# A change to a kernel

A Trainium2 kernel in raw Bass. Each change is traced through the code before it is run; then its result is given, and at the end why.

## The inputs

From the reference program:

~~~python
D_MODEL = 1024
BATCH = 1
SEQ = 256
DEPTH = 1
DEC_BATCH = 8
DEC_SEQ = 8
PAST_LEN = 2048
PAGE_SIZE = 128
N_BRANCH = 4
BRANCH_W = D_MODEL // 4
POOL_WINDOWS = (2, 4, 8, 16)
POOL_GROUPS = len(POOL_WINDOWS)
POOL_GW = BRANCH_W // POOL_GROUPS
POOL_HIST = max(POOL_WINDOWS) - 1
CONF_WIDTH = 31
CONF_HIST = CONF_WIDTH - 1
SCONV_WIDTH = 3
SCONV_HIST = SCONV_WIDTH - 1
CHUNK = 128
SGU_HEADS = 4
SGU_HW = BRANCH_W // SGU_HEADS
N_GROUPS = 4
EXPERTS_PER_GROUP = 8
N_EXPERTS = N_GROUPS * EXPERTS_PER_GROUP
TOP_K = 2
D_EXPERT = D_MODEL // 4
RMS_EPS = 1e-6
LN_EPS = 1e-5
COLS = (BRANCH_W, 2 * BRANCH_W, 3 * BRANCH_W, 2 * BRANCH_W, N_BRANCH * D_MODEL)
IN_COLS = sum(COLS)
SPLITS = [sum(COLS[:i + 1]) for i in range(len(COLS) - 1)]
kernel_name = 'hybrid_pool_conv_sgu_hmoe_step'
~~~

The reference program's inputs, by name, type and shape:

~~~text
x_prompt: float32 [1, 256, 1024]
x_sample: float32 [8, 8, 1024]
state_pool: float32 [1, 8, 15, 256]
state_conv: float32 [1, 8, 30, 256]
state_sconv: float32 [1, 8, 2, 256]
norm1_g: float32 [1, 1024]
w_in: float32 [1, 1024, 6144]
pool_w: float32 [1, 4, 64, 64]
pool_scale: float32 [1, 256]
conf_dw: float32 [1, 31, 256]
conf_dw_b: float32 [1, 256]
conf_ln_g: float32 [1, 256]
conf_ln_b: float32 [1, 256]
sconv_w: float32 [1, 3, 256]
sgu_ln_g: float32 [1, 256]
sgu_ln_b: float32 [1, 256]
sgu_ws: float32 [1, 4, 128, 128]
sgu_b: float32 [1, 4, 128]
w_branch: float32 [1, 4, 256, 1024]
w_out: float32 [1, 1024, 1024]
norm2_g: float32 [1, 1024]
router_g: float32 [1, 1024, 4]
router_g_b: float32 [1, 4]
router_e: float32 [1, 1024, 32]
router_e_b: float32 [1, 32]
w_gate: float32 [1, 32, 1024, 256]
w_up: float32 [1, 32, 1024, 256]
w_down: float32 [1, 32, 256, 1024]
final_g: float32 [1024]
~~~

## The kernel

This version passes the check below. Parts that the changes do not touch are left out, as marked.

~~~python
from contextlib import ExitStack
import concourse.bass as bass
from concourse import mybir
F32 = mybir.dt.float32
F32R = mybir.dt.float32r
I32 = mybir.dt.int32
ALU = mybir.AluOpType
ACT = mybir.ActivationFunctionType
AX_X = mybir.AxisListType.X
P = 128
D = 1024
KT = D // P
# ... lines 13 to 15 left out
TILES = ((0, 128), (128, 128), (256, 64))
NT = len(TILES)
# ... lines 18 to 24 left out
NE = NG * EG
PAIRS = NE // 2
QE = 4
QUADS = NE // QE
F = 256
FK = F // P
CAP = 64
QS = QE * CAP
CH = 256
N_PROJ = 2048 // CH
N_GATE = NBR * D // CH
N_OUT = D // CH
# ... lines 37 to 40 left out
RMS_EPS, LN_EPS = 1e-6, 1e-5
# ... lines 42 to 47 left out
def build(nc, a, o):
    ctx = ExitStack()
    sems = {}
    def sb(name, shape, dt=F32, stack=ctx):
        return stack.enter_context(nc.sbuf_tensor(name, shape, dt))
    def sem(name):
        if name not in sems:
            sems[name] = ctx.enter_context(nc.semaphore(name))
        return sems[name]
# ... lines 57 to 64 left out
    tail_dram = nc.dram_tensor("state_tail_rows", (3, NSM, BW), F32).ap()
    x_tok = sb("x_tok", [P, NT, D])
    ident = sb("ident", [P, P])
# ... lines 68 to 74 stand in the diff
    rw = sb("rw", [P, KT, NG + NE])
    rb = sb("rb", [P, NG + NE])
    ss = sb("ss", [P, NT])
    ssc = sb("ssc", [P, NT, N_OUT])
    ms = sb("ms", [P, NT])
    root = sb("root", [P, NT])
# ... lines 81 to 87 stand in the diff
        return sb(name, shape, dt, mixer)
    xh = pa("xh", [P, KT, T], F32R)
    xl = pa("xl", [P, KT, T], F32R)
    proj = pa("proj", [P, 16, T])
    merged = pa("merged", [P, KT, T])
    g1b = pa("g1b", [P, D])
    prm_rows = pa("prm_rows", [NPRM, BW])
    pool_rows = pa("pool_rows", [NB * HP, BW])
    conv_rows = pa("conv_rows", [NB * HC // 2, 2, BW])
    sconv_rows = pa("sconv_rows", [NB * HS, BW])
    ws_rows = pa("ws_rows", [P, 4, P])
    invc = pa("invc", [P, CT, NPR])
    pext = pa("pext", [P, CT, EP])
    prm = pa("prm", [P, CT, NPRM])
    wsT = pa("wsT", [P, 4, P])
    wsS = pa("wsS", [NSM, 4, NSM])
    bS = pa("bS", [P, CT, P])
    pw = pa("pw", [P, CT, P])
    cext = pa("cext", [P, CT, EC])
    zext = pa("zext", [P, CT, ES])
    cacc = pa("cacc", [P, CT, T])
    vn = pa("vn", [P, CT, T])
    sqb = pa("sqb", [P, CT, T])
    lnr = pa("lnr", [P, T])
    v_tok = pa("v_tok", [P, NT, BW])
    tail_sb = pa("tail_sb", [TAIL, 3, BW])
    sig = [pa(f"sig{q}", [P, T]) for q in range(2)]
    prod = [pa(f"prod{q}", [P, T]) for q in range(2)]
    brh = pa("brh", [P, NBR * CT, T], F32R)
    brl = pa("brl", [P, NBR * CT, T], F32R)
# ... lines 118 to 123 stand in the diff
    merged_flat = merged[:, :, :].rearrange("p k t -> p (k t)")
    sum2 = merged_flat[:, 0:CT * EP].rearrange("p (c e) -> p c e", c=CT)
    sum4 = merged_flat[:, CT * EP:2 * CT * EP].rearrange("p (c e) -> p c e", c=CT)
# ... lines 127 to 130 left out
    def pb(name, shape, dt=F32):
        return sb(name, shape, dt, moe)
    with nc.sbuf_tensor("xn2", [P, NT, D], F32) as xn2:
        pass
    yh = pb("yh", [P, 2, D], F32R)
    yl = pb("yl", [P, 2, D], F32R)
    xn2T = pb("xn2T", [P, KT, T])
    xnh = pb("xnh", [P, NT, D], F32R)
    xnl = pb("xnl", [P, 2, D], F32R)
# ... lines 140 to 155 left out
    pos = pb("pos", [P, NT, NE])
    over = pb("over", [P, NT, NE])
# ... lines 158 to 171 left out
    sg = [pb(f"sg{s}", [P, F]) for s in range(2)]
    hh = [pb(f"hh{s}", [P, F]) for s in range(2)]
    hhT = [pb(f"hhT{s}", [P, FK, P]) for s in range(2)]
# ... lines 175 to 180 stand in the diff
    w_out3 = a["w_out"][0].rearrange("(k p) n -> p k n", p=P)
    w_br3 = a["w_branch"][0].rearrange("b (k p) n -> p (b k) n", p=P)
    x_rows = [a["x_prompt"][0, 0:128, :], a["x_prompt"][0, 128:256, :],
              a["x_sample"].rearrange("b s d -> (b s) d")]
    y_rows = [o["y_prompt"][0, 0:128, :], o["y_prompt"][0, 128:256, :],
# ... lines 186 to 188 left out
    w_down4 = a["w_down"][0].rearrange("e (p k) d -> e p k d", k=FK)
# ... lines 190 to 203 left out
    BACK = [(t, half) for half in range(2) for t in range(NT)]
# ... lines 205 to 210 left out
    def _(sp):
        for t, (_, n) in enumerate(TILES):
            sp.dma_start(x_tok[0:n, t, :], x_rows[t]).then_inc(x_in[t], 16)
            if t == 0:
                sp.dma_start(g1b[:, :], a["norm1_g"][0:1, :].to_broadcast([P, D])).then_inc(sem("g1_in"), 16)
        def load_plain(c):
            src, n0 = (w_in3, c * CH) if c < N_PROJ else (w_out3, (c - FIRST_OUT) * CH)
            sp.dma_start(raw[c % 2][:, 0:KT, :], src[:, :, n0:n0 + CH]).then_inc(raw_in[c % 2], 16)
# ... lines 219 to 234 left out
        for h in range(4):
            q = 64 * (h % 2)
            sp.dma_start(bS[q:q + 64, h // 2, :],
                         a["sgu_b"][0, h:h + 1, :].to_broadcast([64, P])).then_inc(small, 16)
# ... lines 239 to 242 left out
        for c in range(2, N_PROJ):
            sp.wait_ge(sem("lo_done"), 2 * (c - 1))
            load_plain(c)
            if c == 3:
                s2 = sem("small2_in")
                sp.dma_start(g2b[:, :], a["norm2_g"][0:1, :].to_broadcast([P, D])).then_inc(s2, 16)
                sp.dma_start(gfb[:, :], a["final_g"].rearrange("(u d) -> u d", u=1).to_broadcast([P, D])).then_inc(s2, 16)
                sp.dma_start(rg[:, :, :], a["router_g"][0].rearrange("(p k) g -> p k g", k=KT)).then_inc(s2, 16)
                sp.dma_start(re[:, :, :], a["router_e"][0].rearrange("(p k) g -> p k g", k=KT)).then_inc(s2, 16)
                sp.dma_start(rb[:, 0:NG], a["router_g_b"][0:1, :].to_broadcast([P, NG])).then_inc(s2, 16)
                sp.dma_start(rb[:, NG:NG + NE], a["router_e_b"][0:1, :].to_broadcast([P, NE])).then_inc(s2, 16)
                sp.dma_start(o["pool_s"][0, :, 0:HP - NS, :],
                             a["state_pool"][0, :, NS:HP, :]).then_inc(sem("out_dma"), 16)
                sp.dma_start(o["conv_s"][0, :, 0:HC - NS, :],
                             a["state_conv"][0, :, NS:HC, :]).then_inc(sem("out_dma"), 16)
        def load_branch(i, branch):
            for m in range(4):
                q = m % 2
                sp.wait_ge(sem("lo_done"), i * 8 + 2 * (N_PROJ + m - 1))
                sp.dma_start(raw[q][:, 0:KT, :],
                             w_in3[:, :, bass.ds(branch * D + (N_PROJ + m) * CH, CH)]).then_inc(raw_in[q], 16)
                sp.dma_start(raw[q][:, KT:KT + CT, :],
                             w_br3[:, bass.ds(branch * CT, CT), m * CH:(m + 1) * CH]).then_inc(wbr_in[q], 16)
# ... lines 266 to 269 left out
        for c in range(FIRST_OUT, FIRST_OUT + N_OUT):
            sp.wait_ge(sem("lo_done"), 2 * (c - 1))
            load_plain(c)
            if c == FIRST_OUT:
                sp.wait_ge(sem("v_tok_done"), 2)
                sp.dma_start(o["sguv_p"][0, 0], v_tok[:, 1, :]).then_inc(sem("out_dma"), 16)
                sp.dma_start(o["sguv_s"][0].rearrange("b s c -> (b s) c"),
                             v_tok[0:NSM, 2, :]).then_inc(sem("out_dma"), 16)
                sp.wait_ge(sem("tail_done"), 2)
                sp.dma_start(o["pool_p"][0, 0], tail_sb[32 - HP:32, 0, :]).then_inc(sem("out_dma"), 16)
                sp.dma_start(o["conv_p"][0, 0], tail_sb[32 - HC:32, 1, :]).then_inc(sem("out_dma"), 16)
                sp.dma_start(o["sconv_p"][0, 0], tail_sb[32 - HS:32, 2, :]).then_inc(sem("out_dma"), 16)
# ... lines 282 to 288 left out
        def load_down(p, s):
            for j in range(2):
                sp.dma_start(wd[s][j][:, :, :], w_down4[p * 2 + j]).then_inc(sem(f"wd_in{s}"), 16)
        sp.wait_ge(sem("mg_lo"), 4)
        sp.wait_ge(sem("out_dma"), 16 * 7)
        sp.wait_ge(sem("tail_out"), 16)
        sp.wait_ge(sem("wsS_in"), 16 * NB)
        load_pair(0, 0)
        sp.wait_ge(sem("wo_mm"), NT * N_OUT)
# ... lines 298 to 303 stand in the diff
                     tail_dram[1].rearrange("(b s) c -> b s c", b=NB)).then_inc(sem("out_dma"), 16)
        sp.dma_start(o["sconv_s"][0],
                     tail_dram[2].rearrange("(b s) c -> b s c", b=NB)[:, NS - HS:NS, :]).then_inc(sem("out_dma"), 16)
        def load_quad(i):
            sp.wait_ge(sem("gu_mm"), i * 2 + 1)
            load_pair(i * 2 + 2, 0)
            if not (isinstance(i, int) and i == 0):
                sp.wait_ge(sem("dn_mm"), i * 2)
                load_down(i * 2 + 1, 1)
            sp.wait_ge(sem("gu_mm"), i * 2 + 2)
            if isinstance(i, int) and i == QUADS - 2:
# ... lines 315 to 321 stand in the diff
        with sp.Fori(1, QUADS - 2) as i:
            load_quad(i)
        load_quad(QUADS - 2)
# ... lines 325 to 328 left out
        with sp.If(flag > 0):
            with sp.Fori(0, NE) as e:
                sp.wait_ge(sem("ov_free"), e + 1)
                sp.dma_start(wgu[0][0][:, 0, :, :], w_gate4[e]).then_inc(sem("ov_in"), 16)
# ... lines 333 to 347 stand in the diff
        pool.wait_ge(const, 2)
        g.affine_select(out=ident[:, :], in_=ident[:, :], compare_op=ALU.not_equal, fill=1.0, base=0,
# ... lines 350 to 362 left out
        def lo(c, q, kn):
            for h, rows in enumerate((slice(0, KH), slice(KH, kn))):
# ... lines 365 to 372 left out
        with pool.Fori(1, N_PROJ // 2) as i:
# ... lines 374 to 380 left out
        with pool.Fori(0, N_GATE // 2) as i:
            for q in range(2):
                lo(i * 2 + (N_PROJ + q), q, KT + CT)
        with pool.Fori(0, N_OUT // 2) as i:
            for q in range(2):
                lo(i * 2 + (FIRST_OUT + q), q, KT)
        pool.wait_ge(sem("wo_mm"), 1)
# ... lines 388 to 392 left out
               allow_small_or_imprecise_dtypes=True)
        g.memset(lgt[:, :, :], 0.0).then_inc(sem("moe_const"), 1)
# ... lines 395 to 403 stand in the diff
            n = TILES[t][1]
            pe.wait_ge(sem("xs_done"), t + 1)
            for m in range(4):
                k = 4 * h + m
                last = tr(banks[u][:, m * P:m * P + n], xs[0:n, t, k * P:(k + 1) * P], ident[0:n, 0:n])
            last.then_inc(sem("xT_mm"), 1)
        def prepare():
            pe.wait_ge(sem("small_in"), 16 * N_SMALL)
            pe.wait_ge(sem("ws_masked"), 1)
            for ct in range(CT):
                cs = slice(ct * P, (ct + 1) * P)
                n = NB * HP
                tr(banks[6][:, ct * n:(ct + 1) * n], pool_rows[:, cs], ident[0:n, 0:n])
                tr(banks[6][:, 240 + ct * 16:256 + ct * 16], sconv_rows[:, cs], ident[0:16, 0:16])
                last = tr(banks[6][:, 272 + ct * NPRM:272 + (ct + 1) * NPRM], prm_rows[:, cs], ident[0:NPRM, 0:NPRM])
            last.then_inc(sem("prep_mm"), 1)
            n = NB * HC // 2
            for h in range(2):
                for ct in range(CT):
                    last = tr(banks[7][:, (2 * h + ct) * n:(2 * h + ct + 1) * n],
                              conv_rows[:, h, ct * P:(ct + 1) * P], ident[0:n, 0:n])
# ... lines 425 to 428 left out
        def split_product(out, wq, k0, kn, cols, mh, ml, m0, half=None):
            for k in range(kn):
                if k == KH and half is not None:
                    pe.wait_ge(sem("lo_done"), half)
# ... lines 433 to 506 left out
        def gate_tile(i, j, extra=None):
# ... lines 508 to 511 left out
            if isinstance(i, int) and g < 4:
# ... lines 513 to 519 left out
            if not (isinstance(i, int) and g < 2):
# ... lines 521 to 529 left out
            gate_tile(0, j, beside_a.get(j))
        for j in range(8):
            gate_tile(1, j, beside_c.get(j))
# ... lines 533 to 545 stand in the diff
                    pe.wait_ge(sem("lo_done"), 2 * (FIRST_OUT + c) + k // KH + 1)
                mh, ml = brh[:, k, t0:t0 + n], brl[:, k, t0:t0 + n]
# ... lines 548 to 554 stand in the diff
            for h in range(2):
                for m in range(4):
                    last = tr(NORM_BANK[2 * t + h][:, m * P:m * P + n], xn2[0:n, t, 4 * h + m:D:KT], ident[0:n, 0:n])
                last.then_inc(sem("n2T_mm"), 1)
        def logits(t):
            t0, n = TILES[t]
            pe.wait_ge(sem("n2T_act"), t + 1)
            pe.wait_ge(sem("n2T_dve"), t + 1)
            if t == 0:
                pe.wait_ge(sem("rw_done"), 1)
            for k in range(KT):
# ... lines 566 to 572 stand in the diff
        out_tile(N_OUT - 1, 1)
        pe.wait_ge(sem("wo_add"), NT * (N_OUT - 1))
        pe.wait_ge(sem("tail_done"), 2)
        norm_rows(0)
        out_tile(N_OUT - 1, 2)
        norm_rows(1)
        logits(0)
# ... lines 580 to 585 stand in the diff
            for u in range(t + 1):
                last = mm(banks[6][:, t * NE:(t + 1) * NE], (before if u == t else ones)[:, :], both[:, u, :],
                          start=(u == 0), stop=(u == t))
        last.then_inc(sem("cum_mm"), 1)
        def rows_in(i):
            pe.wait_ge(sem("g_built"), i + 1)
            for u in range(4):
                if not (isinstance(i, int) and i == 0):
                    if u == 0:
                        pe.wait_ge(sem("xg_done"), i * 4)
                    elif u == 3:
                        pe.wait_ge(sem("xg_done"), i * 4 + 1)
                elif u == 3:
                    pe.wait_ge(sem("xg_done"), 1)
                for j in range(2):
                    k = 2 * u + j
                    out = ring[IN_BANK[u]][:, j * QS:(j + 1) * QS]
                    for t, rows in ((0, xnh), (0, xnl), (1, xnh), (1, xnl), (2, xnh)):
                        last = mm(out, rows[:, t, k:D:KT], onehot[:, t, :, :].rearrange("p e c -> p (e c)"),
# ... lines 605 to 615 left out
        def gate_up(p, s, i):
            pe.wait_ge(sem("xg_done"), i * 4 + 4)
            pe.wait_ge(sem(f"wgu_in{s}"), i * 64 + 64)
            if not (isinstance(p, int) and p < 2):
                pe.wait_ge(sem("h_done"), p - 1)
            for k in range(KT):
                for j in range(2):
                    q = 64 * j
                    last = mm(psG[s][q:q + 64, :].rearrange("p (w f) -> p w f", w=2),
# ... lines 625 to 627 left out
        def turn_hidden(p, s, i):
            pe.wait_ge(sem("h_done"), p + 1)
            pe.wait_ge(sem("cw_ev"), i + 1)
            if not (isinstance(p, int) and p == 0):
                pe.wait_ge(sem("hte_done"), p)
            for k in range(FK):
                last = tr(psT[:, k * P:(k + 1) * P], hh[s][:, k:F:FK], ident[:, :])
# ... lines 635 to 641 stand in the diff
                for k in range(FK):
# ... lines 643 to 649 stand in the diff
            last.then_inc(sem("dn_mm"), 1)
        def back(i, after):
            pe.wait_ge(sem("yl_done"), i * 4 + 4)
            pe.wait_ge(sem("st_ev"), i * 2 + 2)
            for u, (t, half) in enumerate(BACK):
                t0, n = TILES[t]
                if u >= 3:
                    pe.wait_ge(sem("sc_add"), i * 6 + (u - 2))
                elif after == "rows":
                    pe.wait_ge(sem("xg_done"), i * 4 + (10 + u))
                out = ring[BACK_BANK[u]][0:n, :]
                for m in range(2):
                    for y, first in ((yh, True), (yl, False)):
                        last = mm(out, slot_tok[:, m, t0:t0 + n], y[:, m, half * 512:(half + 1) * 512],
                                  start=(m == 0 and first), stop=(m == 1 and not first))
                last.then_inc(sem("sc_mm"), 1)
        def turn_slots(i):
            pe.wait_ge(sem("gs_built"), i + 1)
            for m in range(2):
                if isinstance(i, int) and i == 0:
# ... lines 670 to 677 left out
        def quad(i):
            first, end = isinstance(i, int) and i == 0, isinstance(i, int) and i == QUADS - 1
            if not first:
                turn_hidden(i * 2 - 1, 1, i)
            gate_up(i * 2, 0, i)
            if not first:
                down(i * 2 - 1, 1, i - 1)
            if not end:
                gate_up(i * 2 + 1, 1, i)
                turn_hidden(i * 2, 0, i)
                rows_in(i + 1)
                pe.wait_ge(sem("hte_done"), i * 2 + 1)
                weights_in(i + 1)
            else:
                turn_hidden(i * 2, 0, i)
            if not first:
                back(i - 1, None if end else "rows")
            if first:
                pe.wait_ge(sem("flag_ready"), 1)
            if end:
                turn_slots(i)
            down(i * 2, 0, i)
            if end:
                gate_up(i * 2 + 1, 1, i)
            if not end:
                turn_slots(i)
        pe.wait_ge(sem("xn_lo"), 2)
        pe.wait_ge(sem("xn_lo_s"), 1)
        rows_in(0)
        weights_in(0)
# ... lines 708 to 714 stand in the diff
        flag = pe.value_load(flag_i[0:1, 0:1], min_val=0, max_val=2 * T)
        with pe.If(flag > 0):
            pe.wait_ge(sem("ov_free"), 1)
            with pe.Fori(0, NE) as e:
                pe.wait_ge(sem("ov_in"), e * 48 + 48)
                for t, (t0, n) in enumerate(TILES):
                    pe.wait_ge(sem("ov_acc"), e * NT + (t + 1))
                    for k in range(KT):
                        last = mm(psG[0][0:n, :].rearrange("p (w f) -> p w f", w=2), xn2T[:, k, t0:t0 + n],
# ... lines 724 to 726 left out
                    for k in range(FK):
                        last = tr(psT[:, k * P:(k + 1) * P], hh[0][:, k:F:FK], ident[:, :])
                    last.then_inc(sem("ov_ht"), 1)
                    pe.wait_ge(sem("ov_hte"), e * NT + (t + 1))
                    for half in range(2):
                        for k in range(FK):
                            last = mm(psY[half][0:n, :], hhT[0][:, k, 0:n],
                                      wd[0][0][:, k, half * 512:(half + 1) * 512],
                                      start=(k == 0), stop=(k == FK - 1))
                    last.then_inc(sem("ov_dn"), 1)
            pe.wait_ge(sem("ov_free"), NE + 1)
        def back_part(u, m):
            t, half = BACK[u]
# ... lines 740 to 745 left out
        pe.wait_ge(sem("st_ev"), QUADS * 2)
        pe.wait_ge(sem("sc_add"), 6 * (QUADS - 1))
# ... lines 748 to 756 left out
    def _(act):
        f = nc.scalar.activation
        def load_table(n, func):
            f(unread[:, n:n + 1], epsb[:, :], func)
        act.wait_ge(sem("const_done"), 1)
        load_table(0, ACT.Sqrt)
        for t, (_, n) in enumerate(TILES):
# ... lines 764 to 766 left out
            f(junk[0:n, :], x_tok[0:n, t, :], ACT.Square, accum_out=ss[0:n, t:t + 1]).then_inc(sem("x_sq"), 1)
            act.wait_ge(sem("x_ms"), t + 1)
            f(root[:, t:t + 1], ms[:, t:t + 1], ACT.Sqrt).then_inc(sem("x_root"), 1)
        def hi(c, q, kn):
            act.wait_ge(raw_in[q], (c - q) // 2 * 16 + 16 if isinstance(c, int) else c * 8 + (16 - 8 * q))
# ... lines 772 to 774 left out
            for rows in (slice(0, KH), slice(KH, kn)):
                f(wh[q][:, rows, :], raw[q][:, rows, :], ACT.Copy).then_inc(sem("hi_done"), 1)
        def rows_high(t):
            t0, n = TILES[t]
            for h in range(2):
                u = 2 * t + h
                act.wait_ge(sem("xT_mm"), u + 1)
                f(xh[:, 4 * h:4 * h + 4, t0:t0 + n],
                  banks[u][:, :].rearrange("p (k c) -> p k c", c=P)[:, :, 0:n], ACT.Copy).then_inc(sem("xT_hi"), 1)
# ... lines 784 to 791 left out
        for c in range(N_PROJ):
            for tl in (2 * c, 2 * c + 1):
                act.wait_ge(sem("pj_mm"), tl + 1)
                f(proj[:, tl, :], banks[tl % 4][:, 0:T], FUNC.get(tl, ACT.Copy)).then_inc(sem("pj_ev"), 1)
# ... lines 796 to 816 left out
        def norm_rows_out(t):
            t0, n = TILES[t]
            act.wait_ge(sem("n2T_mm"), 2 * t + 1)
            f(xn2T[:, 0:4, t0:t0 + n], NORM_BANK[2 * t][:, :].rearrange("p (k c) -> p k c", c=P)[:, :, 0:n],
              ACT.Copy).then_inc(sem("n2T_act"), 1)
# ... lines 822 to 824 left out
        def sqrt(n):
# ... lines 826 to 828 left out
            f(lnr[:, :], banks[7][:, 0:T], ACT.Sqrt, bias=epsb[:, 0:1]).then_inc(sem("ln_root"), 1)
        def br_high(n, src):
            act.wait_ge(sem("br_val"), n)
            f(brh[:, n * CT:(n + 1) * CT, :], src, ACT.Copy).then_inc(sem("br_hi"), 1)
# ... lines 833 to 860 left out
        with act.Fori(2, NBR - 1) as i:
# ... lines 862 to 865 left out
        def merged_high(n):
            act.wait_ge(sem("mg_add"), 26 + 2 * n)
# ... lines 868 to 878 stand in the diff
            act.wait_ge(sem("wo_add"), NT * c + t + 1)
            if c or t:
                act.wait_ge(sem("n2_sq"), NT * c + t)
            f(sq_out[0:n, :], x_tok[0:n, t, c * CH:(c + 1) * CH], ACT.Square,
              accum_out=ssc[0:n, t, c:c + 1]).then_inc(sem("n2_sq"), 1)
        for c in range(N_OUT - 1):
# ... lines 885 to 888 left out
        for t in range(NT):
            part_square(N_OUT - 1, t)
            act.wait_ge(sem("n2_ms"), t + 1)
            f(root[:, t:t + 1], ms[:, t:t + 1], ACT.Sqrt).then_inc(sem("n2_root"), 1)
# ... lines 893 to 895 left out
        for t in (2, 0, 1):
            n = TILES[t][1]
            f(xnh[0:n, t, :], xn2[0:n, t, :], ACT.Copy).then_inc(sem("xn_hi"), 1)
# ... lines 899 to 902 left out
        def rows_out(i):
            for u in range(4):
                act.wait_ge(sem("ga_mm"), i * 4 + (u + 1))
                f(xgT[:, 2 * u:2 * u + 2, :], ring[IN_BANK[u]][:, :].rearrange("p (k c) -> p k c", k=2),
                  ACT.Copy).then_inc(sem("xg_done"), 1)
        def silu(p, s):
            act.wait_ge(sem("gu_mm"), p + 1)
            if not (isinstance(p, int) and p < 2):
                act.wait_ge(sem("h_done"), p - 1)
            f(sg[s][:, :], psG[s][:, 0:F], ACT.Silu).then_inc(sem("sg_done"), 1)
        def y_high(p, s):
            for half in range(2):
                if isinstance(p, int) and p == PAIRS - 1 and half == 0:
                    act.wait_ge(sem("dn_first"), 1)
                elif half == 0 or (isinstance(p, int) and p == PAIRS - 1):
                    act.wait_ge(sem("dn_mm"), p + 1)
                f(yh[:, s, half * 512:(half + 1) * 512], psY[half][:, :], ACT.Copy).then_inc(sem("yh_done"), 1)
        def slots_out(i):
            for m in range(2):
                act.wait_ge(sem("st_mm"), i * 2 + (m + 1))
                f(slot_tok[:, m, :], ring[TURN_BANK[m]][:, 0:T], ACT.Copy).then_inc(sem("st_ev"), 1)
        def quad(i):
            first, end = isinstance(i, int) and i == 0, isinstance(i, int) and i == QUADS - 1
            silu(i * 2, 0)
            if not first:
                y_high(i * 2 - 1, 1)
            if end:
# ... lines 930 to 936 stand in the diff
        rows_out(0)
        act.wait_ge(sem("xn_lo"), 2)
        act.wait_ge(sem("xn_lo_s"), 1)
        quad(0)
        with act.Fori(1, QUADS - 1) as i:
            quad(i)
        quad(QUADS - 1)
        act.wait_ge(sem("flag_ready"), 1)
        flag = act.value_load(flag_i[0:1, 0:1], min_val=0, max_val=2 * T)
        with act.If(flag > 0):
            with act.Fori(0, NE) as e:
                for t, (_, n) in enumerate(TILES):
# ... lines 949 to 955 stand in the diff
            if u:
# ... lines 957 to 965 stand in the diff
        own = Steps(dve, "dve_step")
        def scale(t, sums, name):
            v.tensor_scalar(ms[:, t:t + 1], sums, 1.0 / D, RMS_EPS, ALU.mult, ALU.add).then_inc(sem(name + "_ms"), 1)
            dve.wait_ge(sem(name + "_root"), t + 1)
            own.step(v.reciprocal(rstd[:, t:t + 1], root[:, t:t + 1]))
            own.last()
        for t, (_, n) in enumerate(TILES):
            dve.wait_ge(sem("x_sq"), t + 1)
            scale(t, ss[:, t:t + 1], "x")
            if t == 0:
                dve.wait_ge(sem("g1_in"), 16)
            v.scalar_tensor_tensor(xs[0:n, t, :], x_tok[0:n, t, :], rstd[0:n, t:t + 1], g1b[0:n, :],
                                   ALU.mult, ALU.mult).then_inc(sem("xs_done"), 1)
        for u in range(2 * NT):
            t, h = u // 2, u % 2
            t0, n = TILES[t]
# ... lines 982 to 986 left out
        for n, w in enumerate(WINDOWS):
# ... lines 988 to 1042 left out
        for ct, part in conv_parts:
            v.tensor_scalar(acc_view(cacc, ct, part), tap_view(cext, LC, HC, ct, part, 0),
                            prm[:, ct, PRM["dw"]:PRM["dw"] + 1], prm[:, ct, PRM["dwb"]:PRM["dwb"] + 1],
                            ALU.mult, ALU.add).then_inc(conv, 1)
        def tap(k):
            for n, (ct, part) in enumerate(conv_parts):
                dve.wait_ge(conv, k * 4 + (n - 3))
                acc = acc_view(cacc, ct, part)
                v.scalar_tensor_tensor(acc, tap_view(cext, LC, HC, ct, part, k), prm[:, ct, bass.ds(k, 1)], acc,
                                       ALU.mult, ALU.add).then_inc(conv, 1)
# ... lines 1053 to 1063 left out
        def merge(i, j):
# ... lines 1065 to 1069 left out
            v.tensor_tensor(prod[j % 2][:, :], sig[j % 2][:, :], banks[4 + j % 2][:, 0:T], ALU.mult).then_inc(sem("gp_done"), 1)
# ... lines 1071 to 1073 left out
            v.tensor_tensor(merged[:, j, :], merged[:, j, :], prod[j % 2][:, :], ALU.add).then_inc(sem("mg_add"), 1)
# ... lines 1075 to 1077 left out
        def normalise(n, x, g, b, done):
# ... lines 1079 to 1087 left out
            last.then_inc(sem(done), 1)
# ... lines 1089 to 1096 left out
        v.tensor_tensor(proj[:, 8:10, :], proj[:, 8:10, :], proj[:, 10:12, :], ALU.mult).then_inc(sem("z_done"), 1)
# ... lines 1098 to 1113 left out
        v.tensor_tensor(proj[:, 10:12, :], proj[:, 10:12, :], proj[:, 6:8, :], ALU.mult).then_inc(sem("br_val"), 1)
# ... lines 1115 to 1125 left out
        for ct in range(CT):
# ... lines 1127 to 1129 left out
            v.tensor_tensor(proj[:, 14 + ct, NPR:T].rearrange("p (b s) -> p b s", b=NB),
                            banks[6 + ct][:, NPR:T].rearrange("p (b s) -> p b s", b=NB),
                            bS[:, ct, 0:NS].unsqueeze(1).to_broadcast([P, NB, NS]), ALU.add).then_inc(sem("mix_read"), 1)
        dve.wait_ge(sem("mix_read"), 2)
        v.tensor_tensor(proj[:, 12:14, :], proj[:, 12:14, :], proj[:, 14:16, :], ALU.mult).then_inc(sem("br_val"), 1)
# ... lines 1135 to 1150 left out
        v.tensor_tensor(cacc[:, :, :], cacc[:, :, :], sqb[:, :, :], ALU.mult).then_inc(sem("br_val"), 1)
# ... lines 1152 to 1174 left out
        for c in range(N_OUT):
            for t, (_, n) in enumerate(TILES):
                dve.wait_ge(sem("wo_mm"), NT * c + t + 1)
                xc = x_tok[0:n, t, c * CH:(c + 1) * CH]
                v.tensor_tensor(xc, xc, banks[3 * (c % 2) + t][0:n, 0:CH], ALU.add).then_inc(sem("wo_add"), 1)
                if c == N_OUT - 1:
# ... lines 1181 to 1186 left out
                    v.scalar_tensor_tensor(xn2[0:n, t, :], x_tok[0:n, t, :], rstd[0:n, t:t + 1], g2b[0:n, :],
                                           ALU.mult, ALU.mult).then_inc(sem("n2_done"), 1)
# ... lines 1189 to 1193 left out
        def op(ins):
            own.step(ins)
            own.last()
# ... lines 1197 to 1215 left out
        for w in range(2):
# ... lines 1217 to 1221 left out
            if w == 0:
                op(v.scalar_tensor_tensor(lem[:, :, :], oh[0][:, :, :], -1.0e38, lem[:, :, :], ALU.mult, ALU.add))
        v.memset(oh[0][64:128, 2, :], 0.0)
        op(v.memset(oh[1][64:128, 2, :], 0.0))
        v.tensor_tensor(both[:, :, :], oh[0][:, :, :], oh[1][:, :, :], ALU.add).then_inc(sem("both_done"), 1)
        v.tensor_tensor(tidx[:, :], topv[1][:, :], topv[0][:, :], ALU.subtract).then_inc(sem("tdiff_done"), 1)
        dve.wait_ge(sem("rt_exp"), 2)
        op(v.tensor_reduce(psel[:, :], gex[:, :, :], axis=AX_X, op=ALU.add))
        v.reciprocal(psel[:, :], psel[:, :])
        op(v.tensor_scalar(tw[0][:, :], ex[:, :], 1.0, None, ALU.add))
        op(v.reciprocal(tw[0][:, :], tw[0][:, :]))
        op(v.tensor_tensor(tw[0][:, :], tw[0][:, :], psel[:, :], ALU.mult))
        op(v.tensor_tensor(tw[1][:, :], tw[0][:, :], ex[:, :], ALU.mult))
        op(v.tensor_tensor(cwt[:, :, :], oh[0][:, :, :], wide(tw[0][:, :], NE), ALU.mult))
        op(v.tensor_tensor(rtmp[:, :, :], oh[1][:, :, :], wide(tw[1][:, :], NE), ALU.mult))
        v.tensor_tensor(cwt[:, :, :], cwt[:, :, :], rtmp[:, :, :], ALU.add).then_inc(sem("cwt_done"), 1)
# ... lines 1238 to 1242 left out
        dve.wait_ge(sem("cum_mm"), 1)
        cum = banks[6][:, 0:NT * NE].rearrange("p (t e) -> p t e", t=NT)
# ... lines 1245 to 1252 stand in the diff
                            ALU.is_equal).then_inc(sem(done), 1)
        one_hot(onehot, 0, "g_built")
        weight_halves()
        v.memset(over[64:128, 2, :], 0.0)
        v.tensor_scalar(over[:, 0:2, :], pos[:, 0:2, :], float(CAP), None, ALU.is_ge)
        op(v.tensor_scalar(over[0:64, 2, :], pos[0:64, 2, :], float(CAP), None, ALU.is_ge))
        v.tensor_reduce(ovs[:, :], over[:, :, :].rearrange("p t e -> p (t e)"), axis=AX_X, op=ALU.add).then_inc(sem("ovs_done"), 1)
        dve.wait_ge(sem("cwt_done"), 1)
        op(v.tensor_tensor(cwo[:, :, :], cwt[:, :, :], over[:, :, :], ALU.mult))
        dve.wait_ge(sem("ovs_mm"), 1)
        v.tensor_copy(flag_i[0:1, :], banks[6][0:1, 256:257]).then_inc(sem("flag_ready"), 1)
        def weights_out(i):
            dve.wait_ge(sem("cw_mm"), i + 1)
            w2 = psT[:, 256:264].rearrange("p (m w e) -> p m w e", m=2, w=2)
            v.tensor_reduce(slot_w[0:64, :], w2[0:64, :, :, 0], axis=AX_X, op=ALU.add)
            v.tensor_reduce(slot_w[64:128, :], w2[64:128, :, :, 1], axis=AX_X, op=ALU.add).then_inc(sem("cw_ev"), 1)
        def hidden(p, s):
            dve.wait_ge(sem("sg_done"), p + 1)
            if not (isinstance(p, int) and p < 2):
                dve.wait_ge(sem("ht_mm"), p - 1)
            v.scalar_tensor_tensor(hh[s][:, :], sg[s][:, :], slot_w[:, s:s + 1],
                                   psG[s][:, F:2 * F], ALU.mult, ALU.mult).then_inc(sem("h_done"), 1)
        def hidden_T(p, s):
            dve.wait_ge(sem("ht_mm"), p + 1)
            v.tensor_copy(hhT[s][:, :, :], psT[:, 0:FK * P].rearrange("p (k c) -> p k c", k=FK)).then_inc(sem("hte_done"), 1)
        def y_low(p, s):
            for half in range(2):
                dve.wait_ge(sem("yh_done"), p * 2 + (half + 1))
# ... lines 1281 to 1283 left out
        def add_back(i, u):
            t, half = BACK[u]
            n = TILES[t][1]
            dve.wait_ge(sem("sc_mm"), i * 6 + (u + 1))
            xc = x_tok[0:n, t, half * 512:(half + 1) * 512]
            bank = banks[u] if isinstance(i, int) and i == QUADS - 1 else ring[BACK_BANK[u]]
            v.tensor_tensor(xc, xc, bank[0:n, :], ALU.add).then_inc(sem("sc_add"), 1)
        def quad(i):
            first, end = isinstance(i, int) and i == 0, isinstance(i, int) and i == QUADS - 1
            if not first:
                hidden_T(i * 2 - 1, 1)
                dve.wait_ge(sem("st_mm"), i * 2)
            one_hot(onehot_s, i, "gs_built")
            if not end:
                dve.wait_ge(sem("cw_mm"), i + 1)
                one_hot(onehot, i + 1, "g_built")
            dve.wait_ge(sem("cw_ev"), i + 1)
            hidden(i * 2, 0)
            if not first:
                y_low(i * 2 - 1, 1)
            if not end:
                hidden(i * 2 + 1, 1)
            hidden_T(i * 2, 0)
            if not end:
                dve.wait_ge(sem("h_done"), i * 2 + 2)
                weights_out(i + 1)
            if not first:
                for u in range(6):
                    add_back(i - 1, u)
            y_low(i * 2, 0)
            if end:
                hidden(i * 2 + 1, 1)
# ... lines 1316 to 1323 left out
        with dve.If(flag > 0):
            dve.wait_ge(sem("sc_add"), 6 * (QUADS - 1))
            v.memset(ovs[:, :], 0.0).then_inc(sem("ov_free"), 1)
            v.memset(ov_cw[:, :], 0.0).then_inc(sem("ov_acc"), 1)
            with dve.Fori(0, NE) as e:
# ... lines 1329 to 1331 left out
                for t, (_, n) in enumerate(TILES):
                    dve.wait_ge(sem("ov_sg"), e * NT + (t + 1))
                    v.scalar_tensor_tensor(hh[0][0:n, :], sg[0][0:n, :], ov_cw[0:n, t:t + 1],
                                           psG[0][0:n, F:2 * F], ALU.mult, ALU.mult).then_inc(sem("ov_h"), 1)
                    dve.wait_ge(sem("ov_ht"), e * NT + (t + 1))
                    v.tensor_copy(hhT[0][:, :, 0:n],
                                  psT[:, 0:FK * P].rearrange("p (k c) -> p k c", k=FK)[:, :, 0:n]).then_inc(sem("ov_hte"), 1)
                    dve.wait_ge(sem("ov_dn"), e * NT + (t + 1))
                    v.tensor_tensor(x_tok[0:n, t, 0:512], x_tok[0:n, t, 0:512], psY[0][0:n, :], ALU.add)
                    v.tensor_tensor(x_tok[0:n, t, 512:D], x_tok[0:n, t, 512:D], psY[1][0:n, :], ALU.add).then_inc(sem("ov_acc"), 1)
                v.memset(ovs[:, :], 0.0).then_inc(sem("ov_free"), 1)
# ... lines 1343 to 1353 stand in the diff
_INS = ['x_prompt', 'x_sample', 'state_pool', 'state_conv', 'state_sconv', 'norm1_g', 'w_in', 'pool_w', 'pool_scale',
        'conf_dw', 'conf_dw_b', 'conf_ln_g', 'conf_ln_b', 'sconv_w', 'sgu_ln_g', 'sgu_ln_b', 'sgu_ws', 'sgu_b',
        'w_branch', 'w_out', 'norm2_g', 'router_g', 'router_g_b', 'router_e', 'router_e_b', 'w_gate', 'w_up',
# ... lines 1357 to 1377 left out
~~~

## The check

Each version is built for the chip and then run in the instruction-level simulator with its race detector on. The run must end, and the outputs must be finite and agree with the reference within bounds. A version can fail by a data race, a semaphore race, a deadlock, NaN or inf, wrong values, a read of memory that it has not written, or a refusal by the build. The simulator fills memory that was never written with NaN and refuses most reads of bytes that still belong to an earlier tile. The race detector takes semaphore waits and drains, with what follows from them, as order. Queue order serves between TensorE's matmuls and transposes, except in the row-tile case below; on another engine it does not order a compute instruction's write after an earlier compute instruction's read, whatever the distance. It also counts as data races, when nothing orders them, two engines on one PSUM bank and 32-partition quadrant, reads included; two matmuls from different row tiles of one tiling mode into one bank and quadrant; and two Pool instructions in which different Q7 cores both read or both write the same 16 partitions, the cores being counted from each operand's start partition. A wait on an engine's compute instruction covers its earlier compute instructions. Most reads of SBUF or PSUM bytes last written under another tensor's name are refused, padding included.

## Change 1, to the kernel above

~~~diff
--- before.py
+++ after.py
@@ -68,7 +68,6 @@
     before = sb("before", [P, P])
     ones = sb("ones", [P, P])
     mean_w = sb("mean_w", [P, P])
-    g2b = sb("g2b", [P, D])
     gfb = sb("gfb", [P, D])
     rg = sb("rg", [P, KT, NG])
     re = sb("re", [P, KT, NE])
@@ -81,7 +80,6 @@
     rstd = sb("rstd", [P, NT])
     epsb = sb("epsb", [P, 1])
     unread = sb("unread", [P, 4])
-    sq_out = sb("sq_out", [P, CH])
     banks = [ctx.enter_context(nc.psum_tensor(f"bank{i}", [P, 512], F32)) for i in range(8)]
     mixer = ExitStack()
     def pa(name, shape, dt=F32):
@@ -118,6 +116,8 @@
     raw = [pa(f"raw{q}", [P, KT + CT, CH]) for q in range(2)]
     wh = [pa(f"wh{q}", [P, KT + CT, CH], F32R) for q in range(2)]
     wl = [pa(f"wl{q}", [P, KT + CT, CH], F32R) for q in range(2)]
+    g2b = pa("g2b", [P, D])
+    sq_out = pa("sq_out", [P, CH])
     proj_flat = proj[:, :, :].rearrange("p k t -> p (k t)")
     xs = proj_flat[:, 0:NT * D].rearrange("p (t d) -> p t d", t=NT)
     junk = proj_flat[:, 4 * D:5 * D]
@@ -175,6 +175,7 @@
     xgT = pb("xgT", [P, KT, QS])
     wgu.append([pb(f"wgu1{j}", [P, 2, KT, F]) for j in range(2)])
     wd = [[pb(f"wd{s}{j}", [P, FK, D]) for j in range(2)] for s in range(2)]
+    wd2 = [pb(f"wd2{j}", [P, FK, D]) for j in range(2)]
     junk2 = xgT[:, :, :].rearrange("p k t -> p (k t)")[:, 0:D]
     moe.close()
     w_in3 = a["w_in"][0].rearrange("(k p) n -> p k n", p=P)
@@ -298,6 +299,9 @@
         load_pair(1, 1)
         load_down(0, 0)
         load_down(1, 1)
+        sp.wait_ge(sem("n2_done"), NT)
+        for j in range(2):
+            sp.dma_start(wd2[j][:, :, :], w_down4[4 + j]).then_inc(sem("wd2_in"), 16)
         sp.dma_start(o["pool_s"][0, :, HP - NS:HP, :],
                      tail_dram[0].rearrange("(b s) c -> b s c", b=NB)).then_inc(sem("out_dma"), 16)
         sp.dma_start(o["conv_s"][0, :, HC - NS:HC, :],
@@ -315,7 +319,7 @@
                 sp.wait_ge(sem("dn_mm"), i * 2 + 1)
                 load_down(i * 2 + 2, 0)
             load_pair(i * 2 + 3, 1)
-            if not isinstance(i, int) or i == 0:
+            if not isinstance(i, int):
                 sp.wait_ge(sem("dn_mm"), i * 2 + 1)
                 load_down(i * 2 + 2, 0)
         load_quad(0)
@@ -333,15 +337,16 @@
                 sp.dma_start(wgu[0][0][:, 1, :, :], w_up4[e]).then_inc(sem("ov_in"), 16)
                 sp.dma_start(wd[0][0][:, :, :], w_down4[e]).then_inc(sem("ov_in"), 16)
             sp.wait_ge(sem("ov_free"), NE + 1)
-        for t, (_, n) in enumerate(TILES):
-            sp.wait_ge(sem("y_done"), t + 1)
-            sp.dma_start(y_rows[t], x_tok[0:n, t, :]).then_inc(sem("out_dma"), 16)
+        for t, done, count in ((0, "y_done", 1), (2, "y_done", 2), (1, "y_mid", 1)):
+            sp.wait_ge(sem(done), count)
+            sp.dma_start(y_rows[t], x_tok[0:TILES[t][1], t, :]).then_inc(sem("out_dma"), 16)
         sp.wait_ge(sem("out_dma"), 16 * (7 + 3 + NT))
     @block.gpsimd
     def _(pool):
         g = nc.gpsimd
         const = sem("const_done")
         g.memset(ss[:, :], 1.0)
+        g.memset(ssc[:, :, :], 1.0)
         g.memset(epsb[:, :], LN_EPS)
         g.memset(pw[:, :, :], 0.0).then_inc(const, 1)
         g.memset(ident[:, :], 0.0).then_inc(const, 1)
@@ -395,9 +400,16 @@
         for t in range(2):
             pool.wait_ge(sem("xn_hi"), t + 2)
             g.tensor_tensor(xnl[:, t, :], xn2[:, t, :], xnh[:, t, :].bitcast(F32), ALU.subtract).then_inc(sem("xn_lo"), 1)
+        pool.wait_ge(sem("f_rstd"), 1)
+        g.scalar_tensor_tensor(x_tok[:, 1, :], x_tok[:, 1, :], rstd[:, 1:2], gfb[:, :],
+                               ALU.mult, ALU.mult).then_inc(sem("y_mid"), 1)
     @block.tensor
     def _(pe):
         mm, tr = nc.tensor.matmul, nc.tensor.transpose
+        def keep_clock(n):
+            for _ in range(n):
+                mm(banks[5][:, 0:4 * P].rearrange("p (u c) -> p u c", u=4), ident[:, :],
+                   ident[:, :].unsqueeze(1).to_broadcast([P, 4, P]), start=True, stop=True)
         pe.wait_ge(sem("const_done"), 3)
         for u in range(2 * NT):
             t, h = u // 2, u % 2
@@ -533,13 +545,13 @@
         with pe.Fori(2, NBR) as i:
             for j in range(8):
                 gate_tile(i, j)
-        def out_tile(c, t):
+        def out_tile(c, t, k0=0, k1=KT):
             q = c % 2
             t0, n = TILES[t]
             out = banks[3 * q + t][0:n, 0:CH]
             if c >= 2:
                 pe.wait_ge(sem("wo_add"), NT * (c - 2) + t + 1)
-            for k in range(KT):
+            for k in range(k0, k1):
                 if c == 0 and t == 0 and k % 2 == 0:
                     pe.wait_ge(sem("mg_lo"), k // 2 + 1)
                 if t == 0 and k % KH == 0:
@@ -548,7 +560,8 @@
                 mm(out, mh, wh[q][:, k, :], start=(k == 0), stop=False)
                 mm(out, mh, wl[q][:, k, :], start=False, stop=False)
                 last = mm(out, ml, wh[q][:, k, :], start=False, stop=(k == KT - 1))
-            last.then_inc(sem("wo_mm"), 1)
+            if k1 == KT:
+                last.then_inc(sem("wo_mm"), 1)
         def norm_rows(t):
             n = TILES[t][1]
             pe.wait_ge(sem("n2_done"), t + 1)
@@ -566,7 +579,11 @@
                 last = mm(banks[7][0:n, t * 64:t * 64 + NG + NE], xn2T[:, k, t0:t0 + n], rw[:, k, :],
                           start=(k == 0), stop=(k == KT - 1))
             last.then_inc(sem("lg_mm"), 1)
-        for c in range(N_OUT - 1):
+        for t in range(NT):
+            out_tile(0, t, 0, KT - 2)
+        for t in range(NT):
+            out_tile(0, t, KT - 2, KT)
+        for c in range(1, N_OUT - 1):
             for t in range(NT):
                 out_tile(c, t)
         out_tile(N_OUT - 1, 0)
@@ -580,6 +597,7 @@
         norm_rows(2)
         logits(1)
         logits(2)
+        keep_clock(10)
         pe.wait_ge(sem("both_done"), 1)
         pe.wait_ge(sem("n2T_dve"), NT)
         for t in range(NT):
@@ -635,7 +653,13 @@
             last.then_inc(sem("ht_mm"), 1)
         def down(p, s, i):
             pe.wait_ge(sem("hte_done"), p + 1)
-            pe.wait_ge(sem(f"wd_in{s}"), i * 32 + 32)
+            if isinstance(p, int) and p == 2:
+                pe.wait_ge(sem("wd2_in"), 32)
+            elif s == 1 or (isinstance(i, int) and i == 0):
+                pe.wait_ge(sem(f"wd_in{s}"), i * 32 + 32)
+            else:
+                pe.wait_ge(sem("wd_in0"), i * 32)
+            wdp = wd2 if isinstance(p, int) and p == 2 else wd[s]
             if not (isinstance(p, int) and p == 0):
                 pe.wait_ge(sem("yl_done"), p * 2)
             for half in range(2):
@@ -643,7 +667,7 @@
                     for j in range(2):
                         q = 64 * j
                         last = mm(psY[half][q:q + 64, :], hhT[s][:, k, q:q + 64],
-                                  wd[s][j][:, k, half * 512:(half + 1) * 512],
+                                  wdp[j][:, k, half * 512:(half + 1) * 512],
                                   start=(k == 0), stop=(k == FK - 1), tile_position=(0, q))
                 if isinstance(p, int) and p == PAIRS - 1 and half == 0:
                     last.then_inc(sem("dn_first"), 1)
@@ -708,7 +732,8 @@
         pe.wait_ge(sem("ovs_done"), 1)
         mm(banks[6][:, 256:257], ones[:, :], ovs[:, :], start=True, stop=True).then_inc(sem("ovs_mm"), 1)
         quad(0)
-        with pe.Fori(1, QUADS - 1) as i:
+        quad(1)
+        with pe.Fori(2, QUADS - 1) as i:
             quad(i)
         quad(QUADS - 1)
         turn_hidden(PAIRS - 1, 1, QUADS - 1)
@@ -868,11 +893,13 @@
             f(brh[:, 2 * n:2 * n + 2, :], merged[:, 2 * n:2 * n + 2, :], ACT.Copy).then_inc(sem("mg_hi"), 1)
         for j in range(8):
             gate(NBR - 1, j)
+            if j == 7:
+                merged_high(2)
+                merged_high(3)
             if j % 2:
                 next_hi(NBR - 1, j, KT + CT if j < 4 else KT)
-            if j > 2 and j % 2:
+            if j in (3, 5):
                 merged_high((j - 3) // 2)
-        merged_high(3)
         load_table(2, ACT.Sqrt)
         def part_square(c, t):
             n = TILES[t][1]
@@ -930,7 +957,9 @@
                 slots_out(i)
                 y_high(i * 2, 0)
             silu(i * 2 + 1, 1)
-            if not end:
+            if end:
+                load_table(3, ACT.Sqrt)
+            else:
                 rows_out(i + 1)
                 y_high(i * 2, 0)
                 slots_out(i)
@@ -949,7 +978,6 @@
                     act.wait_ge(sem("ov_gu"), e * NT + (t + 1))
                     f(sg[0][0:n, :], psG[0][0:n, 0:F], ACT.Silu).then_inc(sem("ov_sg"), 1)
         y_high(PAIRS - 1, 1)
-        load_table(3, ACT.Sqrt)
         for u, (t, half) in enumerate(BACK):
             n = TILES[t][1]
             act.wait_ge(sem("sc_add"), 6 * (QUADS - 1) + u + 1)
@@ -957,9 +985,8 @@
                 act.wait_ge(sem("f_sq"), u)
             f(junk2[0:n, 0:512], x_tok[0:n, t, half * 512:(half + 1) * 512], ACT.Square,
               accum_out=ssc[0:n, t, half:half + 1]).then_inc(sem("f_sq"), 1)
-            if half:
-                act.wait_ge(sem("f_ms"), t + 1)
-                f(root[:, t:t + 1], ms[:, t:t + 1], ACT.Sqrt).then_inc(sem("f_root"), 1)
+        act.wait_ge(sem("f_ms"), 1)
+        f(root[:, :], ms[:, :], ACT.Sqrt).then_inc(sem("f_root"), 1)
     @block.vector
     def _(dve):
         v = nc.vector
@@ -1245,8 +1272,6 @@
         op(v.scalar_tensor_tensor(pos[:, :, :], cum, 1.0, both[:, :, :], ALU.add, ALU.mult))
         op(v.tensor_scalar(pos[:, :, :], pos[:, :, :], 1.0, None, ALU.subtract))
         op(v.tensor_copy(pos[64:128, 2, :], pos[0:64, 2, :]))
-        op(v.tensor_scalar(over[:, :, :], pos[:, :, :], 9.0, 1000.0, ALU.is_ge, ALU.mult))
-        op(v.tensor_tensor(pos[:, :, :], pos[:, :, :], over[:, :, :], ALU.add))
         def one_hot(out, i, done):
             v.tensor_tensor(out[:, :, :, :], pos[:, :, bass.ds(i * QE, QE)].unsqueeze(3).to_broadcast([P, NT, QE, CAP]),
                             slot_no[:, :].unsqueeze(1).unsqueeze(1).to_broadcast([P, NT, QE, CAP]),
@@ -1343,11 +1368,16 @@
         y_low(PAIRS - 1, 1)
         for u in range(NT):
             add_back(QUADS - 1, u)
-        for t, (_, n) in enumerate(TILES):
-            add_back(QUADS - 1, NT + t)
-            dve.wait_ge(sem("f_sq"), NT + t + 1)
-            op(v.tensor_tensor(ss[0:n, t:t + 1], ssc[0:n, t, 0:1], ssc[0:n, t, 1:2], ALU.add))
-            scale(t, ss[:, t:t + 1], "f")
+        for u in range(NT, 2 * NT):
+            add_back(QUADS - 1, u)
+        dve.wait_ge(sem("f_sq"), 2 * NT)
+        op(v.tensor_tensor(ss[:, :], ssc[:, :, 0], ssc[:, :, 1], ALU.add))
+        v.tensor_scalar(ms[:, :], ss[:, :], 1.0 / D, RMS_EPS, ALU.mult, ALU.add).then_inc(sem("f_ms"), 1)
+        dve.wait_ge(sem("f_root"), 1)
+        v.reciprocal(rstd[:, :], root[:, :]).then_inc(sem("f_rstd"), 1)
+        dve.wait_ge(sem("f_rstd"), 1)
+        for t in (0, 2):
+            n = TILES[t][1]
             v.scalar_tensor_tensor(x_tok[0:n, t, :], x_tok[0:n, t, :], rstd[0:n, t:t + 1], gfb[0:n, :],
                                    ALU.mult, ALU.mult).then_inc(sem("y_done"), 1)
     ctx.close()
~~~

### Trace

1. Hunks in order.
- `g2b` (4096 B) and `sq_out` (1024 B) move from `ctx` to the end of `mixer`.
- `wd2`, 2 x 8192 B, is added at the end of `moe`.
- SP: after `n2_done` ≥ 3, `wd2` gets experts 4 and 5 (`wd2_in`); quad 0 no longer loads `wd[0]`; the output order becomes 0, 2, 1 with `y_mid`.
- Pool: memset of `ssc`; a final `scalar_tensor_tensor` on `x_tok` tile 1.
- PE: `keep_clock(10)` into bank 5; `out_tile(0, …)` split at k = 6; `down` waits and operand; `quad(1)` unrolled.
- ACT: `merged_high(2)`, `(3)` before the last `next_hi`; table load earlier; one final Sqrt.
- DVE: two `pos`/`over` instructions removed; the final norm batched.

2. Space. The mixer peak is unchanged, since 5120 B only change stack. The `moe` phase changes by +16384 − 5120 = +11264 B. Printed `moe` tensors (with both `wgu` sets) come to about 177 KB (thousands of bytes) and `ctx` to about 21 KB, against about 212,800. The small tensors on left-out lines decide the total, so it cannot be formed; the visible names (`onehot`, `onehot_s`, `slot_tok`, routing tables) suggest roughly 13 KB, which would fit.

3. Could an early `moe` load overwrite `g2b` while DVE still reads it? The last wait before `load_pair(1, 1)` and `load_down` is the one for `wo_mm`. With T = 320 the mixer tensors before `g2b` come to about 183 KB, so with the base `g2b` starts near byte 204000. If the build fits, `wd` ends 16384 B below the limit at most, at about 196,400. Only `wd2` can reach `g2b` or `sq_out`, and it waits `sp.wait_ge(sem("n2_done"), NT)`. The third `n2_done` is on the last `g2b` reader. The last `sq_out` writes raise `n2_sq`; ACT's `n2_root` comes after them and feeds the `rstd` that DVE uses. Both are closed.

4. `wd_in0` counts, QUADS = 8. The start loads p = 0: 32. Quad 0 now loads nothing into `wd[0]`. The Fori trip i = 1 loads p = 4 after `dn_mm` ≥ 3: 64. i = 2 loads p = 6: 96. `load_quad(6)` loads p = 14: 224. PE: p = 0 waits 32; p = 2 waits `wd2_in` 32 and reads `wd2`; p = 4 (i = 2) waits 64; p = 14 (i = 7) waits 224. Each agrees. Each reload waits for a `dn_mm` after the PE wait it could confuse, so no foreign increment can fill a count. Slot 1: `down(1, 1, 0)` waits 32, p = 3 waits 64, unchanged.

5. Unrolled `quad(1)`: p = 2 and 3 are ints but not below 2, so `gate_up` still waits `h_done` ≥ 1 and 2. `rows_in(2)` takes the non-zero branch. `back(0, "rows")` has no int special case: `sc_add` ≥ 0 + (u − 2), `xg_done` ≥ 10 + u. Parts of `weights_in` and `turn_slots` are left out.

6. `out_tile(0, …)` split. Trips: tiles 0, 1, 2 with k = 0..5 into banks 0, 1, 2, then k = 6, 7 each. Start is only at k = 0 and stop only at k = 7, one bank per group, so no group's bits are cleared by another. Tile 0's first pass waits `mg_lo` 1, 2, 3, its second waits 4; tiles 1 and 2 follow on the same queue. `wo_mm` still rises three times per c.

7. Banks 1 and 2 are now written after `mg_lo` ≥ 3 instead of 4. Might ACT still be reading a gate there? The third low half needs the third high half, `merged_high(2)`, which ACT issues after `gate(NBR - 1, 7)`. Its completion covers ACT's earlier gate reads. DVE reads `banks[4 + j % 2]`. The `mg_lo` lines are left out, but a low half cannot precede its high half.

8. ACT reorder: `merged_high(3)` waits `mg_add` ≥ 32, which needs ACT's gate 7, already issued, and PE's gate tile 7. The `next_hi` now behind it converts an out-projection chunk that no gate tile uses. No cycle appears in the printed waits.

9. `keep_clock`: is bank 5 free? It is `banks[3 * 1 + 2]`, last read by DVE for c = 3, t = 2. `norm_rows(2)` waits `n2_done` ≥ 3, after that read. If `NORM_BANK` holds bank 5, `logits(2)` has waited `n2T_act` and `n2T_dve` ≥ 3. Output and moving operand are both [128, 4, 128], 512 fp32 columns, one bank. Later users on PE follow in queue order. `ident` is covered by `const_done` ≥ 3.

10. Removed DVE lines: they pushed positions from 9 upward past CAP. Without them slots 0..63 are used and `over` is still formed from `pos` ≥ 64. `over` is fully written before `cwo` and `ovs`: rows 64..127 of tile 2 by memset, the rest by the two compares. `op(v.tensor_copy(pos[64:128, 2, :] …))` still waits for its own completion before `one_hot`. With a zero flag every engine skips its `If`; PE afterwards still waits `st_ev` and `sc_add` itself.

11. Batched norm: DVE issues all six `add_back`, then waits `f_sq` ≥ 6; ACT needs only `sc_add` up to 48, so there is no cycle. `ssc[64:128, 2, 0:2]` is read for the first time; the Pool memset to 1.0 fills it before `const_done`, which ACT waited for, and ACT's `f_sq` carries that to DVE. The ss-to-ms read follows `op`. ACT's Sqrt waits `f_ms` 1, the reciprocal waits `f_root` 1, and both readers of `rstd` wait `f_rstd` 1. `ms`, `root` and `rstd` had earlier readers, all closed through `n2_root` and `n2_done` chains.

12. Pool's final operation: `x_tok` tile 1 has its last DVE write and ACT read before `f_rstd`. `gfb` shares `small2_in` with `g2b`; DVE's wait for that count is on left-out lines. All operands are SBUF and PSUM is not touched. The Trainium skill does not say whether this form is barred on GpSimd. SP waits `y_done` 1, `y_done` 2, `y_mid` 1, matching tiles 0, 2, 1.

13. The earlier Sqrt table load writes only `unread[:, 3:4]`; a Silu in the overflow branch would get its own table load, by the Trainium skill's account that loads are placed before activations needing them.

14. No fault was found in the printed lines. The riskiest new access is `wd2` over `g2b`, closed by `sp.wait_ge(sem("n2_done"), NT)`. What remains is the space total and the GpSimd instruction. The forecast is a pass.

Verdict before the run: it passes the check (chance of passing: 80 in 100).

### Result

The version was refused by the build.

~~~text
ValueError: I-507: Engine Pool is invalid for TensorScalarPtr instruction. Must be DVE. A scalar_tensor_tensor runs only on the Vector engine (DVE), and the compiler refuses the program. Use nc.vector.scalar_tensor_tensor
  line 1405, in kernel: build(nc, ins, outs)
  line 344, in build: @block.gpsimd
  line 404, in _: g.scalar_tensor_tensor(x_tok[:, 1, :], x_tok[:, 1, :], rstd[:, 1:2], gfb[:, :],
~~~

## Trying a fix

The message refuses the program at line 404, reached through the `@block.gpsimd` body at line 344: `g.scalar_tensor_tensor(x_tok[:, 1, :], ...)` becomes a TensorScalarPtr instruction, which Pool may not run. Change 1 adds that call. Step 12 left its legality open. Every other printed `scalar_tensor_tensor` goes through `v`, so the slip stands once. A repair can form `x_tok * rstd * gfb` for tile 1 on Pool, keeping the split of the final scaling, in a form that Pool accepts. The kernel already uses `g.tensor_tensor` there. Two such multiplies serve, with `rstd[:, 1:2]` broadcast along the row as a tensor, which avoids a pointer scalar. The second reads and rewrites the first's output, so it needs a completion wait between them. `y_mid` stays on the second, so SP still stores finished data.

~~~diff
--- before.py
+++ after.py
@@ -402,6 +402,8 @@
             g.tensor_tensor(xnl[:, t, :], xn2[:, t, :], xnh[:, t, :].bitcast(F32), ALU.subtract).then_inc(sem("xn_lo"), 1)
         pool.wait_ge(sem("f_rstd"), 1)
-        g.scalar_tensor_tensor(x_tok[:, 1, :], x_tok[:, 1, :], rstd[:, 1:2], gfb[:, :],
-                               ALU.mult, ALU.mult).then_inc(sem("y_mid"), 1)
+        g.tensor_tensor(x_tok[:, 1, :], x_tok[:, 1, :], rstd[:, 1:2].to_broadcast([P, D]),
+                        ALU.mult).then_inc(sem("y_mid_scaled"), 1)
+        pool.wait_ge(sem("y_mid_scaled"), 1)
+        g.tensor_tensor(x_tok[:, 1, :], x_tok[:, 1, :], gfb[:, :], ALU.mult).then_inc(sem("y_mid"), 1)
     @block.tensor
     def _(pe):
~~~

Both replacements are plain `tensor_tensor` multiplies over SBUF, the kind Pool already runs, in the same product order. `f_rstd` covers the last DVE writes of `x_tok` tile 1 and `rstd`, and the new wait orders the two multiplies. All allocations precede line 404, so the space total seems to fit. The risks are the broadcast of a one-column operand, one more semaphore, and a race or wrong count elsewhere in change 1 that the build refusal hid. The traced waits make those unlikely. Chance of passing: 85 in 100.

The patched version passed the check.

The run confirms that this patch cures the refusal and that the check found nothing else in change 1; the patched version was not run on a chip. It gives up only the single fused instruction: Pool still scales tile 1, now in two multiplies, and no other printed place needs mending. No run left out the wait on `y_mid_scaled`, so its necessity is not shown by a run.

## Why change 1 failed

The deciding rule comes from the build's message: a `scalar_tensor_tensor` runs on the Vector engine only. No order of events, count or wait enters into it.

The passing kernel issued this final product on `v` for all three tiles, so the rule was met there. Its printed Pool compute code uses `memset`, `affine_select` and `tensor_tensor`.

On a chip. The build refuses this version, so no program exists and nothing reaches a chip.

The trace in hindsight. Step 12 checked memory, order and counts for the new Pool instruction, but left open whether GpSimd accepts this form. Step 14 named "the GpSimd instruction" as remaining and still forecast a pass at 80.

The code gave a warning: every other printed `scalar_tensor_tensor` is called on `v`, and no other printed Pool line takes a pointer scalar. That pattern suggests the limit without proving it.

The recounted numbers hold: `wd_in0` reaching 64, 96 and 224, `mg_lo` 1 to 4, `mg_add` 32 and `sc_add` 48. The space total that step 2 left open is settled by the patched version, which keeps `wd2`, `g2b` and `sq_out` where this change put them and passes. No second fault showed.

To carry over. When a change moves an instruction to another engine, check that engine against that exact instruction form before tracing order. A `scalar_tensor_tensor` belongs on the Vector engine and is refused on Pool, where the plain `tensor_tensor` multiply was accepted.
